# A change to a kernel

A Trainium2 kernel in Tile. Each change is traced through the code before it is run; then its result is given, and at the end why.

## The inputs

From the reference program:

~~~python
D_MODEL = 1024
BATCH = 1
SEQ = 256
DEPTH = 1
N_META = 16
BLOCK = 128
WINDOW = 128
ATTN_PAD = BLOCK - N_META
ATTN_WIDTH = D_MODEL // 2
HEAD_DIM = 64
N_Q_HEADS = ATTN_WIDTH // HEAD_DIM
N_KV_HEADS = 2
GQA = N_Q_HEADS // N_KV_HEADS
KV_WIDTH = N_KV_HEADS * HEAD_DIM
SSM_WIDTH = D_MODEL - ATTN_WIDTH
SSM_CH = 16
SSM_GROUPS = SSM_WIDTH // SSM_CH
SSM_STATE = 64
DT_MIN = 0.001
DT_MAX = 0.1
IN_WIDTH = ATTN_WIDTH + 2 * KV_WIDTH + SSM_WIDTH
PEER_HEADS = 8
PEER_N_KEYS = 128
PEER_EXPERTS = PEER_N_KEYS * PEER_N_KEYS
PEER_TOPK = 16
PEER_DK = 256
PEER_HALF = PEER_DK // 2
PEER_CHUNK = 256
NORM_EPS = 1e-6
MASK_VALUE = -1e30
DEPTH_2 = 2
A_HEADS = D_MODEL // (2 * HEAD_DIM)
B_HEADS = D_MODEL // (4 * HEAD_DIM)
C_HEADS = D_MODEL // (2 * HEAD_DIM)
D_HEADS = D_MODEL // (2 * HEAD_DIM)
D_KV_HEADS = D_HEADS // 4
A_W = A_HEADS * HEAD_DIM
B_W = B_HEADS * 2 * HEAD_DIM
C_W = C_HEADS * HEAD_DIM
D_W = D_HEADS * HEAD_DIM
D_KV_W = D_KV_HEADS * HEAD_DIM
MOBA_TOPK = 3
def setup_inputs(seed=0):
    out = dict(first_inputs(seed))
    for name, value in second_inputs(seed + 1).items():
        if name != "x":
            out[name + "_2"] = value
    return out
def setup_inputs(seed=0):
    import zlib
    import numpy as np
    out = dict(_drawn_inputs(seed))
    spreads = {}
    factors = {'q_norm_g': 3.518,
     'k_norm_g': 3.047,
     'attn_sinks': 38.056,
     'ssm_a_re': 8.0,
     'ssm_glu_b': 5.324,
     'attn_out_g': 3.241,
     'ssm_out_g': 3.164,
     'norm2_g': 3.062,
     'qkn_e_2': 6.618,
     'lam_e_2': 3.998,
     'subln_e_2': 4.211,
     'ln_o_2': 3.708,
     'qkn_o_2': 8.0,
     'phi_pe_2': 7.138}
    for name, (base, spread) in spreads.items():
        noise = np.random.default_rng([zlib.crc32(name.encode()), seed]).standard_normal(out[name].shape)
        drawn = base * np.exp(spread * noise) if base else spread * noise
        out[name] = jnp.asarray(drawn.astype(out[name].dtype))
    for name, factor in factors.items():
        out[name] = (out[name] * factor).astype(out[name].dtype)
    return out
~~~

## The kernel

This version passes the check below. Parts that the changes do not touch are left out, as marked.

~~~python
import math
from contextlib import ExitStack
import numpy as np
import concourse.bass as bass
import concourse.tile as tile
from concourse import mybir
import concourse._compat as _compat
def _quiet(msg, *args, **kwargs):
    pass
_compat.warn_once_per_call_stack = _quiet
_compat.log.warn_once_per_call_stack = _quiet
FT = mybir.dt.float32
# ... lines 13 to 16 left out
OP = mybir.AluOpType
AX = mybir.AxisListType
T = 256
L = 272
# ... lines 21 to 27 left out
QPERM = [0, 4, 1, 5, 2, 6, 3, 7]
# ... lines 29 to 31 left out
def _cols(table, spec):
    off = 0
    for name, n in spec:
        table[name] = (off, off + n)
        off += n
    return off
NPKA = _cols(PKA, [("are", 16), ("aim", 16), ("ldt", 16), ("n1g", 8), ("pow", 7)])
NPK1 = _cols(PK1, [("bre", 256), ("bim", 256), ("cre", 256), ("cim", 256), ("dk", 64), ("glub", 4), ("ag", 4), ("sg", 4),
                   ("qg", 1), ("kg", 1), ("sink", 8), ("m0", 144), ("m1", 272)])
# ... lines 41 to 47 stand in the diff
    def __init__(self, nc, wpool, spool, jobs, bufs, ahead):
        self.nc, self.wpool, self.spool, self.bufs, self.ahead = nc, wpool, spool, bufs, ahead
        self.units = []
        for ap, n, eng in jobs:
            for i in range(ap.shape[1]):
                self.units += [(ap[:, i, q * n:(q + 1) * n], n, eng[(2 * i + q) % len(eng)]) for q in range(2)]
        self.loaded = []
# ... lines 55 to 57 left out
        self.more = None
    def widen(self, pool, n):
        self.more = (pool, n, len(self.cut))
        self.ahead += n
    def load(self, upto):
        while len(self.loaded) <= min(upto, len(self.units) - 1):
            ap, n, _ = self.units[len(self.loaded)]
            t = self.wpool.tile([128, 1024], FT, tag="w", name="w")[:, :n]
            self.issued.append(self.nc.sync.dma_start(t, ap))
            self.loaded.append(t)
    def fill(self):
        while len(self.cut) < min(self.taken + 1 + self.ahead, len(self.units)):
# ... lines 70 to 76 left out
            Lo = pool.tile([128, 1024], FR, tag="L", name="Lo")[:, :n]
            self.last = self.nc.scalar.copy(H, self.loaded[u])
            eng.tensor_sub(Lo, self.loaded[u], H.bitcast(FT))
            self.cut.append((H, Lo))
# ... lines 81 to 84 left out
class Flow:
# ... lines 86 to 89 left out
    def later(self, steps, fn):
        self.due.append([steps, fn])
# ... lines 92 to 118 left out
    def spend(self, t):
        while t > 0:
            d = next(self.bg, None)
            if d is None:
# ... lines 123 to 133 left out
SJ = 8
SC = L // SJ
def first_half(c):
    nc, tc, A = c.nc, c.tc, c.A
    V, G = nc.vector, nc.gpsimd
    f = Flow(c)
    with ExitStack() as ctx:
        one = ctx.enter_context(tc.tile_pool(name="b1", bufs=1, reuse_waits="tile"))
        pin = tc.tile_pool(name="b1in", bufs=1, side="right", reuse_waits="tile")
        inp = pin.__enter__()
        pa = one.tile([128, NPKA], FT, name="pka")
# ... lines 145 to 149 left out
        nc.sync.dma_start(c.cstt, A["cst"])
        c.feed.load(1)
        pk = one.tile([128, NPK1], FT, name="pk1")
        nc.sync.dma_start(pk, A["pk1"])
        c.feed.load(4)
        def P1(n):
            if n in PKA:
                a, b = PKA[n]
                return pa[:, a:b]
            a, b = PK1[n]
            return pk[:, a:b]
        x = c.h
        ssm = Ssm(c, one, P1)
# ... lines 163 to 166 left out
        hH = inp.tile([128, 8, L], FR, name="hH")
        hL = inp.tile([128, 8, L], FR, name="hL")
# ... lines 169 to 174 left out
        nc.scalar.activation(mt, mt, AF.Copy, scale=r[:16, 2:3])
        def turn(k):
            p = c.psum("m")
            nc.tensor.transpose(p[:, 0:16], mt[:, k * 128:(k + 1) * 128], c.ident[:16, :16])
            for th in range(2):
                nc.tensor.transpose(p[:, 16 + th * 128:144 + th * 128], xs[th][:, k * 128:(k + 1) * 128], c.ident)
            g = P1("n1g")[:, k:k + 1]
            c.turned = nc.scalar.activation(hH[:, k], p[:, :L], AF.Copy, scale=g)
            c.split = V.scalar_tensor_tensor(hL[:, k], p[:, :L], g, hH[:, k].bitcast(FT), op0=OP.mult, op1=OP.subtract)
# ... lines 184 to 186 left out
        for q in range(4):
            H, Lo = c.feed.take()
            for k2 in range(2):
                k = 2 * q + k2
                for ct in range(4):
                    s = slice(k2 * 512 + ct * 128, k2 * 512 + (ct + 1) * 128)
                    c.mm3(up[ct][:, :L], H[:, s], Lo[:, s], hH[:, k], hL[:, k], k == 0, k == 7)
# ... lines 194 to 200 left out
        vr = one.tile([128, 2, 128], FT, name="vr")
        vb = one.tile([128, 2, 4, 64], FT, name="vb")
        kT = one.tile([128, L], FT, name="kT")
        qT = one.tile([128, 4, T], FT, name="qT")
# ... lines 205 to 292 left out
        def attention():
# ... lines 294 to 297 left out
            with tc.tile_pool(name="b1a", bufs=1, side="right", reuse_waits="tile") as work:
# ... lines 299 to 301 left out
                for th in range(2):
                    nk = 144 + 128 * th
                    S = work.tile([128, 8, L], FT, tag="S", name="S", bufs=2)
                    st = work.tile([128, 4, 8], FT, tag="st", name="st", bufs=2)
                    for h in range(8):
# ... lines 307 to 309 left out
                        V.tensor_tensor_reduce(out=S[:, h, :nk], in0=sp[:, :nk], in1=P1("m1" if th else "m0"), scale=1.0,
                                               scalar=P1("sink")[:, h:h + 1], op0=OP.add, op1=OP.max, accum_out=st[:, 0, h:h + 1])
# ... lines 312 to 314 left out
                    V.tensor_tensor(st[:, 2], P1("sink"), st[:, 1], op=OP.add)
                    nc.scalar.activation(st[:, 2], st[:, 2], AF.Exp)
                    for h in range(8):
                        nc.scalar.activation(S[:, h, :nk], S[:, h, :nk], AF.Exp, bias=st[:, 1, h:h + 1], accum_out=st[:, 3, h:h + 1])
# ... lines 319 to 321 left out
                    nc.scalar.copy(Pm, S[:, :, 0:16])
                    ready.append((S, st, Pm))
                f.mark("exps")
                c.weighed = []
                for th in range(2):
                    S, st, Pm = ready[th]
                    jobs = [(Pm.rearrange("p h m -> p (h m)"), None)]
                    jobs += [(S[:, h, 16 + 128 * kb:144 + 128 * kb], (h, kb)) for h in range(8) for kb in range(th + 1)]
                    o = c.psum("o")
                    prev = None
                    for j0 in list(range(0, len(jobs), 4)) + [None]:
                        nxt = None
                        if j0 is not None:
                            p = c.psum("m")
                            grp = jobs[j0:j0 + 4]
                            for n, (ap, _) in enumerate(grp):
                                c.weighed.append(nc.tensor.transpose(p[:, n * 128:(n + 1) * 128], ap, c.ident))
                            PT = work.tile([128, 512], FT, tag="PT", name="PT", bufs=2)
                            nc.scalar.copy(PT[:, :len(grp) * 128], p[:, :len(grp) * 128])
                            nxt = (grp, PT)
                            yield 109 * len(grp)
                        if prev:
                            for n, (_, hk) in enumerate(prev[0]):
                                lhs = prev[1][:, n * 128:(n + 1) * 128]
                                if hk is None:
# ... lines 347 to 350 left out
                                nc.tensor.matmul(o[:, h * 64:(h + 1) * 64], lhs, vr[:, kb, b:b + 64],
                                                 start=False, stop=True, skip_group_check=True)
                            yield 214 * len(prev[0])
                        prev = nxt
                    V.tensor_tensor(by_head(attn[:, th]), by_head(o), st[:, 3, :, None].to_broadcast([128, 8, 64]), op=OP.mult)
                    nc.scalar.activation(S[:, 0:2].rearrange("p a b -> p (a b)")[:, :512], attn[:, th], AF.Square, accum_out=ass[:, th:th + 1])
# ... lines 357 to 360 left out
                for k in range(4):
                    p = c.psum("m")
                    for th in range(2):
                        nc.tensor.transpose(p[:, th * 128:(th + 1) * 128], attn[:, th, k * 128:(k + 1) * 128], c.ident)
                    nc.scalar.activation(aH[:, k], p[:, :T], AF.Copy, scale=P1("ag")[:, k:k + 1])
                    V.scalar_tensor_tensor(aL[:, k], p[:, :T], P1("ag")[:, k:k + 1], aH[:, k].bitcast(FT), op0=OP.mult, op1=OP.subtract)
                    yield 220
                yield from out_part(aH, aL, ar)
# ... lines 369 to 371 left out
        work = ctx.enter_context(tc.tile_pool(name="b1g", bufs=1, side="right", reuse_waits="tile"))
        zH, zL, zr = ssm_glu(c, work, P1, ssm.zT, res["glu"])
        for _ in out_part(zH, zL, zr, "pm"):
            pass
class Ssm:
    def __init__(self, c, one, P1):
        self.c, self.nc, self.one, self.P1 = c, c.nc, one, P1
        self.V = c.nc.vector
    def temp(self, name, i):
        return self.one.tile([128, 2304], FT, tag="t%d" % i, name=name)
    def product(self, re, im, a, b, t, E=None, behind=None):
# ... lines 383 to 385 left out
        for op in ops if behind is not None else ():
            self.c.after(op, behind)
        E.tensor_tensor(re, re, t[0], op=OP.subtract)
        return E.tensor_tensor(im, im, t[1], op=OP.add)
    def angles(self):
        nc, V, P1, one = self.nc, self.V, self.P1, self.one
        small = lambda n: one.tile([128, 16], FT, name=n)
        dt, self.ar, th = small("dt"), small("ar"), small("th")
        nc.scalar.activation(dt, P1("ldt"), AF.Exp)
        V.tensor_tensor(th, P1("aim"), dt, op=OP.mult)
        V.tensor_tensor(self.ar, P1("are"), dt, op=OP.mult)
        self.mag = one.tile([128, 2, 16], FT, name="mag")
        nc.scalar.activation(self.mag[:, 0], self.ar, AF.Exp)
        nc.scalar.activation(self.mag[:, 1], self.ar, AF.Exp, scale=float(SJ))
        flat = lambda t: t.rearrange("p n j -> p (n j)")
        ang, kk, s2, s1, pc = (one.tile([128, 7, 16], FT, name="pw%d" % i) for i in range(5))
        V.tensor_tensor(ang, th[:, None, :].to_broadcast([128, 7, 16]), P1("pow")[:, :, None].to_broadcast([128, 7, 16]), op=OP.mult)
# ... lines 403 to 405 left out
        V.tensor_scalar(kk, kk, MAGIC_ROUND, None, op0=OP.subtract)
# ... lines 407 to 410 left out
        nc.scalar.activation(s2, ang, AF.Sin, scale=0.5)
        V.tensor_tensor(s2, s2, s2, op=OP.mult)
        V.tensor_scalar(pcf, s2, -2.0, 1.0, op0=OP.mult, op1=OP.add)
    def coefficients(self):
        nc, V, P1, one = self.nc, self.V, self.P1, self.one
        self.A = A = one.tile([128, 2, 16, SJ + 1], FT, name="A")
        t2 = one.tile([128, 2, 16, 4], FT, name="At")
# ... lines 418 to 421 left out
        for n in (1, 2, 4):
            w = lambda z, k: A[:, z, :, k]
            bc = lambda z: A[:, z, :, n:n + 1].to_broadcast([128, 16, n])
            new = slice(n + 1, 2 * n + 1)
            self.product(A[:, 0, :, new], A[:, 1, :, new], [A[:, z, :, 1:n + 1] for z in range(2)], [bc(z) for z in range(2)],
                         [t2[:, z, :, :n] for z in range(2)])
        nr, den, t0, t1, cr, ci = (one.tile([128, 16], FT, name="c%d" % i) for i in range(6))
        ni = A[:, 1, :, 1]
        V.tensor_scalar(nr, A[:, 0, :, 1], -1.0, None, op0=OP.add)
        V.tensor_tensor(den, P1("are"), P1("are"), op=OP.mult)
        V.tensor_tensor(t0, P1("aim"), P1("aim"), op=OP.mult)
        V.tensor_tensor(den, den, t0, op=OP.add)
        V.reciprocal(den, den)
        V.tensor_tensor(t0, nr, P1("are"), op=OP.mult)
        V.tensor_tensor(t1, ni, P1("aim"), op=OP.mult)
        V.tensor_tensor(cr, t0, t1, op=OP.add)
        V.tensor_tensor(cr, cr, den, op=OP.mult)
        V.tensor_tensor(t0, ni, P1("are"), op=OP.mult)
        V.tensor_tensor(t1, nr, P1("aim"), op=OP.mult)
        V.tensor_tensor(ci, t0, t1, op=OP.subtract)
        V.tensor_tensor(ci, ci, den, op=OP.mult)
        self.c12 = cr, ci
    def powers(self):
        nc, c, V, P1, one, A = self.nc, self.c, self.V, self.P1, self.one, self.A
        cr, ci = self.c12
        bre, bim = (P1(n).rearrange("p (j q) -> p j q", j=16) for n in ("bre", "bim"))
        self.pre = one.tile([128, 4096], FT, tag="T", name="pre")
# ... lines 449 to 453 left out
        self.bd = [one.tile([128, 16, 2, 16], FT, name="bd%d" % i) for i in range(2)]
        for z in range(2):
            nc.gpsimd.memset(self.bd[z], 0.0)
            for g in range(2):
                r = slice(64 * g, 64 * g + 64)
                nc.scalar.copy(self.bd[z][r, :, g], bb[z][r])
        shape = [128, 16, SJ, 16]
        cut = lambda t: t[:, :16 * SJ * 16].rearrange("p (j m q) -> p j m q", j=16, m=SJ)
        self.W = [self.temp("W", z) for z in range(2)]
        t = [self.temp("tw", 2 + z) for z in range(2)]
        self.wdone = self.product(cut(self.W[0]), cut(self.W[1]), [A[:, z, :, :SJ, None].to_broadcast(shape) for z in range(2)],
                     [bb[z][:, :, None, :].to_broadcast(shape) for z in range(2)], [cut(x) for x in t])
    def enter(self, up):
        nc, c, one = self.nc, self.c, self.one
        uP = one.tile([128, 4 * L], FT, tag="uP", name="uP").rearrange("p (a j c) -> p a j c", a=4, j=SJ)
        self.U = U = one.tile([128, 32, SC], FT, name="U")
# ... lines 470 to 475 stand in the diff
            self.had = [nc.sync.dma_start(U[16 * m:16 * m + 16], src[:, j])]
    def maps(self):
        nc, c, V, P1, one = self.nc, self.c, self.V, self.P1, self.one
        self.WT = [self.temp("WT", 2 + z)[:, :2048].rearrange("p (j n) -> p j n", j=16) for z in range(2)]
        for z in range(2):
            for i in range(4):
                p = c.psum("m")
                for k in range(4):
                    nc.tensor.transpose(p[:, k * 128:(k + 1) * 128], self.W[z][:, (4 * i + k) * 128:(4 * i + k + 1) * 128], c.ident)
                nc.scalar.copy(self.WT[z][:, 4 * i:4 * i + 4].rearrange("p a b -> p (a b)"), p)
    def tables(self):
        nc, c, V, one = self.nc, self.c, self.V, self.one
        G = nc.gpsimd
        self.R = R = one.tile([128, 2, 16, SC], FT, name="R")
# ... lines 490 to 492 left out
        for i in range(6):
            n = 2 ** i
            k = min(n, SC - n)
            self.product(R[:, 0, :, n:n + k], R[:, 1, :, n:n + k], [R[:, z, :, :k] for z in range(2)],
                         [self.cs[z][:, 1 + i, :, None].to_broadcast([128, 16, k]) for z in range(2)], [t[:, z, :, :k] for z in range(2)], E=G)
        self.mags = one.tile([128, 16, SC], FT, name="mags")
        nc.scalar.copy(self.mags, self.mag[:, 1, :, None].to_broadcast([128, 16, SC]))
        V.memset(self.mags[:, :, 0:1], 0.0)
    def outputs(self):
        nc, c, V, P1, one = self.nc, self.c, self.V, self.P1, self.one
        A = self.A
        shape = [128, 16, SJ + 1, 16]
        self.G = [one.tile(shape, FT, name="G%d" % z) for z in range(2)]
        C = [P1(n).rearrange("p (j q) -> p j q", j=16)[:, :, None, :].to_broadcast(shape) for n in ("cre", "cim")]
        a = [A[:, z, :, :, None].to_broadcast(shape) for z in range(2)]
        t = [self.temp("tg", z).rearrange("p (j m q) -> p j m q", j=16, q=16) for z in range(2)]
        for op in (V.tensor_tensor(self.G[0], C[0], a[0], op=OP.mult), V.tensor_tensor(t[0], C[1], a[1], op=OP.mult)):
            c.after(op, c.kept)
        V.tensor_tensor(self.G[0], self.G[0], t[0], op=OP.subtract)
# ... lines 512 to 521 stand in the diff
            o = p[q:q + 32, (j // 4) * 128:(j // 4) * 128 + 128]
            for z in range(2):
                m = nc.tensor.matmul(o, self.bd[z][:, j].rearrange("p a b -> p (a b)"), self.G[z][:, j, :SJ].rearrange("p a b -> p (a b)"),
                                     start=(z == 0 and j < 4), stop=(z == 1), tile_position=(0, q), skip_group_check=True)
# ... lines 526 to 544 stand in the diff
                p = c.psum("b")
                for j in range(j0, j0 + n):
                    left = nc.tensor.matmul(p[:, (j - j0) * 2 * SC:(j - j0 + 1) * 2 * SC], self.WT[z][:, j],
                                     self.U[:, 2 * j:2 * j + 2].rearrange("p g c -> p (g c)"), start=True, stop=True)
                v = p[:, :n * 2 * SC].rearrange("p (j g c) -> p j g c", j=n, g=2)
                for g in range(2):
                    r = slice(64 * g, 64 * g + 64)
# ... lines 552 to 557 stand in the diff
        m1, m2 = room("m1", 1), room("m2", 2)
        V.tensor_tensor(m1, st, both(0), op=OP.mult)
        V.tensor_tensor(m2, st, both(1), op=OP.mult)
        V.tensor_tensor(m1[:, 0], m1[:, 0], m2[:, 1], op=OP.add)
        V.tensor_tensor(m1[:, 1], m1[:, 1], m2[:, 0], op=OP.subtract)
        yield 2000
        sc = room("sc", 3)
# ... lines 565 to 568 left out
        V.tensor_tensor(m1, sc, both(0), op=OP.mult)
        V.tensor_tensor(m2, sc, both(1), op=OP.mult)
        t = self.temp("S", 2)
        S = [t[:, 1024 * z:1024 * z + 1024].rearrange("p (j g c) -> p j g c", j=16, g=2) for z in range(2)]
        for z in range(2):
            nc.gpsimd.memset(S[z], 0.0)
            for g in range(2):
# ... lines 576 to 582 stand in the diff
                                    zero[:, None, :].to_broadcast([128, 2, 2048]))
        yield 2000
        zc = self.temp("zc", 3)[:, :2048].rearrange("p (h i j q) -> p h i j q", h=2, i=SJ, j=8)
# ... lines 586 to 620 stand in the diff
            c.after(m, self.ylast)
        for k in range(4):
            for co in range(4):
                m = nc.tensor.matmul(acc[co // 2][:, co % 2 * T:co % 2 * T + T], glu()[:, k * 512 + co * 128:k * 512 + (co + 1) * 128], self.zT[:, k],
                                     start=(k == 0 and co % 2 == 0), stop=(k == 3), skip_group_check=True)
                if k == 0:
                    if co % 2:
                        c.after(m, first)
# ... lines 629 to 632 left out
def ssm_glu(c, work, P1, zT, glu):
    nc = c.nc
    V = nc.vector
    hb = work.tile([128, 4], FT, name="hb")
    V.tensor_scalar(hb, P1("glub"), 0.5, None, op0=OP.mult)
# ... lines 638 to 642 left out
    for co in range(4):
        t = work.tile([128, T], FT, tag="y", name="tg", bufs=2)
        nc.scalar.activation(t, glu[co // 2][:, co % 2 * T:co % 2 * T + T], AF.Tanh, bias=hb[:, co:co + 1], scale=0.5)
        cut = lambda x: x.rearrange("p (i c) -> p i c", i=SJ)
        V.scalar_tensor_tensor(z2[:, co].rearrange("p (c i) -> p i c", i=SJ), cut(t), 1.0, cut(zT[:, co]), op0=OP.add, op1=OP.mult)
        nc.scalar.activation(zH[:, co], z2[:, co], AF.Copy, scale=P1("sg")[:, co:co + 1])
        V.scalar_tensor_tensor(zL[:, co], z2[:, co], P1("sg")[:, co:co + 1], zH[:, co].bitcast(FT), op0=OP.mult, op1=OP.subtract)
        sq = work.tile([128, T], FT, tag="sqz", name="sqz", bufs=4)
        V.tensor_tensor(sq, z2[:, co], z2[:, co], op=OP.mult)
        sqs.append(sq)
    for co, sq in enumerate(sqs):
        for th in range(2):
            nc.tensor.matmul(ps[th][:, 0:1], sq[:, th * 128:(th + 1) * 128], c.cst("ones"), start=(co == 0), stop=(co == 3))
# ... lines 656 to 660 left out
    V.tensor_scalar(zh, zr, 0.5, None, op0=OP.mult)
    return zH, zL, zh
def rows_T(c, h, g, xH, xL):
    nc = c.nc
    for k in range(8):
        p = c.psum()
        for th in range(2):
            nc.tensor.transpose(p[:, th * 128:(th + 1) * 128], h[:, th, k * 128:(k + 1) * 128], c.ident)
        nc.scalar.activation(xH[:, k], p[:, :T], AF.Copy, scale=g[:, k:k + 1])
# ... lines 670 to 674 left out
def peer(c, raw, xH, xL, refill):
    nc, tc, A = c.nc, c.tc, c.A
    V, G = nc.vector, nc.gpsimd
    with ExitStack() as ctx:
# ... lines 679 to 681 left out
        at = [NB * T]
# ... lines 683 to 694 left out
        for n in range(4):
            qp = [c.psum() for _ in range(4)]
            for q in range(4):
                H, Lo = c.feed.take()
                for k2 in range(2):
                    k = 2 * q + k2
                    for ct in range(4):
                        s = slice(k2 * 512 + ct * 128, k2 * 512 + ct * 128 + 128)
                        c.mm3(qp[ct][:, :T], H[:, s], Lo[:, s], hH[:, k], hL[:, k], k == 0, k == 7)
                pk.spend(n)
            if n == 1:
                for th in range(2):
                    nc.scalar.activation(h[:, th], h[:, th], AF.Copy, scale=c.hr[:, th:th + 1])
                rows_T(c, h, c.cst("g2"), xH, xL)
            for ct in range(4):
                j = 4 * n + ct
                nc.scalar.copy(qT[j // 8][:, j % 8], qp[ct][:, :T])
# ... lines 712 to 716 left out
        c.sent.append(pw.tile([128, 2, 32], FT, name="sent3", bufs=1))
# ... lines 718 to 721 left out
        for blk in range(NB):
            H, Lo = c.feed.take()
            p = c.psum()
            for k in range(8):
                s = slice(k * 128, k * 128 + 128)
# ... lines 727 to 739 left out
            if not pk.sends and not fetched:
                fetched = True
                for i in range(8):
                    b = slice(16 * i, 16 * i + 16)
                    pk.wait(nc.gpsimd.dma_start(act[:, b, 128:], c.wscr[:, b]).ins, pk.last)
            want = min(128 // GT, -(-(blk + 1 - first) * (128 // GT) // (GATED - first)))
            while len(built) < min(want + 1, 128 // GT):
                built.append(pick(c, pw, len(built), sel, wT))
# ... lines 748 to 753 left out
        pw = ctx.enter_context(tc.tile_pool(name="pv", bufs=3, reuse_waits="tile"))
        def back(blk):
            ga = pw.tile([128, 2, T], FT, tag="ga", name="ga", bufs=4)
            backs.append(nc.sync.dma_start(ga, c.ascr[blk // AB][:, blk % AB:blk % AB + 2]))
# ... lines 758 to 765 left out
        def mm(w, th, last):
            aH, aL, H, Lo, first = w
            s = slice(th * 128, th * 128 + 128)
# ... lines 769 to 772 left out
        for blk in range(NB):
            if blk % 2 == 0:
                ga = raws.pop(0)
                if blk + 4 < NB:
                    raws.append(back(blk + 4))
            H, Lo = c.feed.take()
            src = act[:, blk]
            V.tensor_tensor(src, ga[:, blk % 2], src, op=OP.mult)
# ... lines 781 to 800 left out
    V.max(out=v[:, 0:8], in_=s)
    V.max_index(i[:, 0:8], v[:, 0:8], s)
    V.match_replace(out=tmp, in_to_replace=v[:, 0:8], in_values=s, imm_value=-3.0e38)
    V.max(out=v[:, 8:16], in_=tmp)
# ... lines 805 to 837 left out
        nc, V = c.nc, c.nc.vector
# ... lines 839 to 903 left out
            V.tensor_scalar(self.sent(n).bitcast(U32)[:, 1], self.code[:, 128 + 32 * n:160 + 32 * n], 128.0, c.cst("tok"), op0=OP.mult, op1=OP.add)
# ... lines 905 to 927 left out
    nc, V = c.nc, c.nc.vector
# ... lines 929 to 937 left out
    nc, V = c.nc, c.nc.vector
# ... lines 939 to 960 left out
class Layer(Flow):
# ... lines 962 to 989 left out
    def mm(self, ps, th, k, H, Lo, k2, n, first, last, src=None):
# ... lines 991 to 1013 left out
    def heads(self, t, g, scale, mark):
        c, nc, r = self.c, self.nc, self.r
        V = nc.vector
        def done(ps):
# ... lines 1018 to 1026 left out
            def turn():
                for th in range(2):
# ... lines 1029 to 1031 left out
                    src, dst = p.rearrange("p (k t) -> p k t", k=4), t[:, :, th * 128:(th + 1) * 128]
# ... lines 1033 to 1056 left out
    def mix_T(self, o, g, th):
# ... lines 1058 to 1063 left out
        src, d = p.rearrange("p (k t) -> p k t", k=4), slice(th * 128, th * 128 + 128)
        mH, mL = self.mH[:, 4 * o:4 * o + 4, d], self.mL[:, 4 * o:4 * o + 4, d]
        nc.scalar.activation(mH, src, AF.Copy, scale=g)
        nc.vector.scalar_tensor_tensor(mL, src, g, mH.bitcast(FT), op0=OP.mult, op1=OP.subtract)
        self.mark("mixed%d%d" % (o, th))
    def add(self, ps, n, th, out=None):
# ... lines 1070 to 1101 left out
    def scores(self, th, q, k, bias, off=0, front=None):
        c, nc = self.c, self.nc
        V = nc.vector
        nk = 128 * (th + 1)
        ts = slice(th * 128, th * 128 + 128)
        S = self.pool.tile([128, 8, T], FT, tag="S", name="S", bufs=2)
# ... lines 1108 to 1120 left out
    def last(self, jobs, v, z, have_v, have_z):
# ... lines 1122 to 1127 left out
        for th in range(2):
            S, st = ready[th]
# ... lines 1130 to 1156 left out
    nc, V = c.nc, c.nc.vector
# ... lines 1158 to 1172 left out
def even(c):
    nc, tc, A = c.nc, c.tc, c.A
    V, G = nc.vector, nc.gpsimd
    with tc.tile_pool(name="ev", bufs=1, reuse_waits="tile") as pool:
# ... lines 1177 to 1191 left out
        def fg():
            yield "bk"
            ready = []
            for th in range(2):
                nk = 128 * (th + 1)
                S, st = y.scores(th, half(qb), half(kb_), lambda h: bias_c[:, h | 1])
# ... lines 1198 to 1208 left out
            for th in range(2):
                S, st, inv = ready[th]
# ... lines 1211 to 1231 left out
def odd(c, out):
    nc, tc, A = c.nc, c.tc, c.A
    V, G = nc.vector, nc.gpsimd
    with tc.tile_pool(name="od", bufs=1, reuse_waits="tile") as pool:
# ... lines 1236 to 1253 left out
        def windows(ps):
# ... lines 1255 to 1261 left out
            src = lambda z, th: raw[:, th, 256:384] if z == 0 else kw[:, th, 0]
# ... lines 1263 to 1283 left out
        def fg():
# ... lines 1285 to 1290 left out
            def ahead(i):
# ... lines 1292 to 1300 left out
                S, st = y.scores(th, half(qd), lambda h: k[64 * (h % 2):64 * (h % 2) + 64], lambda h: bias_c[:, QPERM[h]], 16 * (1 - z),
                                 lambda h, p: V.tensor_tensor(sc[:, h], p, bias[:, h], op=OP.add))
                V.tensor_tensor(st[:, 4], st[:, 3], gh(th, 1 + z), op=OP.mult)
                for h in range(8):
                    V.tensor_scalar(S[:, h, :nk], S[:, h, :nk], st[:, 4, h:h + 1], None, op0=OP.mult)
                if z == 0:
                    cmp_weights(y, sc, gh(th, 0))
                ready[i] = S, sc
            yield from compress(y, XS, w1, gg, kT[0], vbd)
# ... lines 1310 to 1313 left out
            for i in range(4):
# ... lines 1315 to 1317 left out
                S, sc = ready[i]
# ... lines 1319 to 1322 left out
                yield from y.weigh(jobs + [(S[:, h, 128 * kb:128 * kb + 128], val[z](h, kb), o[:, h * 64:h * 64 + 64], False)
# ... lines 1324 to 1328 left out
            yield from y.last([(th, half(qc), half(kc), lambda h: bias_c[:, h]) for th in range(2)], vc, zc, "cv", "cz")
# ... lines 1330 to 1334 left out
    V = nc.vector
# ... lines 1336 to 1346 left out
def blocks(y, raw):
    c, nc, pool = y.c, y.nc, y.pool
    V, G = nc.vector, nc.gpsimd
    X, XS = [], []
    for z in range(2):
        p = c.psum("m")
        for th in range(2):
            nc.tensor.transpose(p[:, th * 128:(th + 1) * 128], raw[:, th, z * 128:(z + 1) * 128], c.ident)
# ... lines 1355 to 1362 left out
        X.append(x)
    yield 2 * STEP
    for z in range(2):
# ... lines 1366 to 1372 left out
        XS.append(xs)
    return XS
def compress(y, XS, w1, gg, kT, vbd):
    c, nc, pool = y.c, y.nc, y.pool
    V = nc.vector
    ph = c.psum("m")
    for z in range(2):
        for n in range(16):
            q = 32 * (n % 4)
            nc.tensor.matmul(ph[q:q + 32, z * 128:(z + 1) * 128], XS[z][:, n], w1[z][:, n * 128:(n + 1) * 128], start=(n < 4), stop=(n >= 12),
                             tile_position=(0, q), skip_group_check=True)
    hp = pool.tile([128, 512], FT, tag="PT", name="hp", bufs=3)[:, :256]
    nc.scalar.copy(hp, ph[:, :256])
    yield STEP
    pt = c.psum("m")
    for z in range(2):
        nc.tensor.transpose(pt[:, z * 128:(z + 1) * 128], hp[:, z * 128:(z + 1) * 128], c.ident)
# ... lines 1390 to 1396 left out
    nc.scalar.activation(h2, h1, AF.Tanh, scale=0.5)
    V.scalar_tensor_tensor(h2, h2, 1.0, h1, op0=OP.add, op1=OP.mult)
    V.tensor_scalar(h2, h2, 0.5, None, op0=OP.mult)
# ... lines 1400 to 1415 left out
    V.tensor_tensor(vbd, p[:, None, :64].to_broadcast([128, 8, 64]), c.cst("bd")[:, :, None].to_broadcast([128, 8, 64]), op=OP.mult)
    yield 2 * STEP
    p2 = c.psum("m")
    nc.tensor.transpose(p2[:, :16], kr, c.ident[:16, :16])
    nc.scalar.activation(kT[:, :16], p2[:, :16], AF.Copy, scale=gg[:, 1:2])
def body(tc, A, out):
# ... lines 1422 to 1424 left out
    with ExitStack() as ctx:
        cpool = ctx.enter_context(tc.tile_pool(name="cst", bufs=1))
# ... lines 1427 to 1430 left out
        cst = cpool.tile([128, NCST], FT, name="cstt")
        c.cstt = cst
        def cget(n):
            a, b = CST[n]
            return cst[:, a:b]
        c.cst = cget
        c.ident = cget("ident")
# ... lines 1438 to 1442 left out
        c.flip = 0
        def evac(dst, src):
            c.flip ^= 1
            if c.flip:
                nc.vector.tensor_copy(dst, src)
            else:
# ... lines 1449 to 1455 stand in the diff
        def raw(pool, ap, tag=None):
            c.nraw += 1
            t = pool.tile([128, 2048], FT, tag=tag or "raw%d" % c.nraw, name="raw%d" % c.nraw)
            nc.sync.dma_start(t, ap)
            return t
        def after(b, a):
            tc.add_manual_dep(b.ins, a.ins.name, mybir.DependencyInfo(mybir.DependencyClass.NoSync, mybir.DependencyReason.DATA), reason="order")
        c.after = after
# ... lines 1464 to 1481 left out
                V.tensor_tensor(t[:, 1], y, y, op=OP.mult)
                V.tensor_tensor(t[:, 1], t[:, 1], t[:, 0], op=OP.mult)
                V.scalar_tensor_tensor(t[:, 2 + i % 2], t[:, 1], 1.5, y, op0=OP.add, op1=OP.mult)
                y = t[:, 2 + i % 2]
            return y
        c.rstd = rstd
# ... lines 1488 to 1494 stand in the diff
            c.h = ph.tile([128, 2, D], FT, name="h")
            psum = banks("psa", p=2, y=1, o=1, m=2, b=2)
            first_half(c)
            psum.__exit__(None, None, None)
            psum = banks("psb", ps=8)
            nc.sync.dma_start(hscr, c.h)
# ... lines 1501 to 1509 left out
            rows_T(c, c.h, cget("g2"), hH, hL)
            with tc.tile_pool(name="hs", bufs=1, reuse_waits="tile") as hp:
# ... lines 1512 to 1517 left out
        def refill(behind):
# ... lines 1519 to 1523 left out
            for m in (nc.sync.dma_start(pk2, A["pk2"]), nc.sync.dma_start(c.x, hscr)):
                after(m, behind)
# ... lines 1526 to 1533 left out
        psum = banks("psc", pr=4, o=1, m=3)
# ... lines 1535 to 1538 left out
def layout(inp):
    f = np.float32
    g = {n: np.asarray(v) for n, v in inp.items()}
    def chunks(w):
        k = w.shape[0] // 128
        return w.reshape(k, 128, -1).transpose(1, 0, 2).reshape(128, -1, 2048)
    A = {}
    A["x"] = g["x"][0]
    A["meta"] = g["meta_tokens"]
    w = g["w_in"][0]
    qp = np.concatenate([np.arange(64 * h, 64 * h + 64) for h in QPERM])
    A["wq"] = chunks(w[:, :512][:, qp])
# ... lines 1551 to 1557 stand in the diff
    def states(a):
        return a.reshape(16, 128).T
    def rep(v):
        return np.broadcast_to(v.reshape(1, -1), (128, v.size))
    def col(v, k):
        return v.reshape(k, 128).T
    A["pka"] = np.concatenate([states(g["ssm_a_re"][0]), states(g["ssm_a_im"][0]), states(np.repeat(g["ssm_log_dt"][0][:, None], 64, 1)),
                               col(g["norm1_g"][0], 8), rep(np.array([1, 8, 16, 32, 64, 128, 256], f))], 1)
    dk = np.zeros((8, 16, 4, 16), f)
    for p in range(16):
        dk[:, p, :, p] = g["ssm_d"][0].reshape(4, 8, 16)[:, :, p].T
    dk = dk.reshape(128, 64)
    p1 = [g["ssm_b_re"][0].reshape(16, 128, 16).transpose(1, 0, 2).reshape(128, 256),
          g["ssm_b_im"][0].reshape(16, 128, 16).transpose(1, 0, 2).reshape(128, 256),
          g["ssm_c_re"][0].transpose(0, 2, 1).reshape(16, 128, 16).transpose(1, 0, 2).reshape(128, 256),
          g["ssm_c_im"][0].transpose(0, 2, 1).reshape(16, 128, 16).transpose(1, 0, 2).reshape(128, 256),
          dk, col(g["ssm_glu_b"][0][cp], 4), col(g["attn_out_g"][0][qp], 4), col(g["ssm_out_g"][0][cp], 4),
# ... lines 1575 to 1577 left out
    A["keys"] = g["peer_sub_keys"][0].reshape(16, 128, 128).transpose(2, 0, 1).reshape(128, 1, 2048)
    A["ut"] = g["peer_u"][0].reshape(128, 64, 2, 8, 128).transpose(4, 1, 2, 3, 0).reshape(128, 64, 2048)
    A["pv"] = g["peer_v"][0].reshape(128, 64, 2, 1024).transpose(0, 1, 2, 3).reshape(128, 64, 2048)
    i, j = np.arange(128)[:, None], np.arange(128)[None]
    z = np.zeros((128, 16), f)
    causal = np.where(j <= i, 0.0, NEG).astype(f)
# ... lines 1584 to 1590 stand in the diff
    A["we"] = np.concatenate([chunks(w[:, 512 * n:512 * n + 512]) for n in (4, 5, 6, 0, 1, 2, 7, 3)], 1)
    w = g["w_out_e_2"][0]
    w = np.concatenate([w[512:], w[:512]], 0)
    A["woe"] = np.concatenate([chunks(w[r:r + 512, n:n + 512]) for r in (0, 512) for n in (0, 512)], 1)
    w = g["w_in_o_2"][0]
    gp = np.concatenate([np.arange(3 * h, 3 * h + 3) for h in QPERM])
# ... lines 1597 to 1600 left out
    A["wog"] = t.reshape(8, 128, 280).transpose(1, 0, 2).reshape(128, 2, 1120)
# ... lines 1602 to 1604 left out
    A["phi1"] = g["phi_w1_2"][0].reshape(2, 16, 128, 128).transpose(2, 0, 1, 3).reshape(128, 2, 2048)
    dist = (128 + i - np.arange(256)[None]).astype(np.float64)
    slope = 2.0 ** -np.arange(1.0, 9.0)
    cnt = ((dist >= 0) & (dist <= 128)).astype(f) + ((dist >= 0) & (dist % 4 == 0)) + ((dist >= 0) & (dist % 16 == 0))
# ... lines 1609 to 1611 left out
    A["bias"] = np.stack([ba, bc], 1).astype(f).reshape(128, 2, 2048)
    q = np.arange(256).reshape(2, 128).T[:, :, None, None]
    n = np.arange(16)[None, None, None]
    end = 16 * n + 31
    cb = np.where((end <= q) & (n < 15), -slope[QPERM][None, None, :, None] * (q - end), NEG).astype(f).reshape(128, 256)
    def two(a):
        return np.concatenate([a, a], 1).T
    p2 = [two(g["qkn_e_2"][0]), two(g["qkn_o_2"][0]), rep(g["lam_e_2"][0]), g["subln_e_2"][0][:, None],
          col(g["ln_e_2"][0], 8), col(g["ln_o_2"][0], 8),
          g["phi_pe_2"][0].reshape(2, 16, 128).transpose(2, 0, 1).reshape(128, 32),
          g["phi_w2_2"][0].transpose(1, 0, 2).reshape(128, 128), cb, np.ones((128, 1), f), np.full((128, 1), 0.5, f)]
    A["pk2"] = np.ascontiguousarray(np.concatenate(p2, 1))
    return {n: np.ascontiguousarray(v) for n, v in A.items()}
def kernel(**inputs):
    import concourse.bacc as bacc
    from concourse.bass_utils import run_bass_kernel_spmd
    arrays = layout(inputs)
    nc = bacc.Bacc("TRN2", target_bir_lowering=False, num_devices=1)
    A = {n: nc.dram_tensor("in_" + n, a.shape, FT, kind="ExternalInput").ap() for n, a in arrays.items()}
# ... lines 1631 to 1634 left out
    return r.results[0]["out_0"].reshape(1, T, D)
~~~

## The check

Each version is built for the chip and then run in the instruction-level simulator with its race detector on. The run must end, and the outputs must be finite and agree with the reference within bounds. A version can fail by a data race, a semaphore race, a deadlock, NaN or inf, wrong values, a read of memory that it has not written, or a refusal by the build. The simulator fills memory that was never written with NaN and refuses most reads of bytes that still belong to an earlier tile. Tile gives a tile its slot at its first write; tiles of one tag take their slots in the order in which the code first writes them, while other ready work may be reordered; a deadlock over slots is found when the kernel is built. The race detector takes semaphore waits and drains, with what follows from them, as order. Queue order serves between TensorE's matmuls and transposes, except in the row-tile case below; on another engine it does not order a compute instruction's write after an earlier compute instruction's read, whatever the distance. It also counts as data races, when nothing orders them, two engines on one PSUM bank and 32-partition quadrant, reads included; two matmuls from different row tiles of one tiling mode into one bank and quadrant; and two Pool instructions in which different Q7 cores both read or both write the same 16 partitions, the cores being counted from each operand's start partition. A wait on an engine's compute instruction covers its earlier compute instructions. Most reads of SBUF or PSUM bytes last written under another tensor's name are refused, padding included.

## Change 1, to the kernel above

~~~diff
--- before.py
+++ after.py
@@ -41,7 +41,7 @@
 NPK2 = _cols(PK2, [("qe", 4), ("qo", 6), ("lam", 256), ("subln", 1), ("lne", 8), ("lno", 8), ("pe", 32), ("phi2", 128),
                    ("cb", 256), ("one", 1), ("half", 1)])
 CST = {}
-NCST = _cols(CST, [("ident", 128), ("iota", 128), ("bd", 8), ("ones", 1), ("g2", 8), ("tok", 1)])
+NCST = _cols(CST, [("ident", 128), ("iota", 128), ("bd", 8), ("ones", 1), ("g2", 8), ("tok", 1), ("gm", 2)])
 class Ctx:
     pass
 class Feed:
@@ -470,6 +470,7 @@
         for ct in range(4):
             nc.scalar.copy(uP[:, ct].rearrange("p j c -> p c j"), up[ct][:, :L].rearrange("p (c j) -> p c j", j=SJ))
             nc.sync.dma_start(c.udr[ct * 128:(ct + 1) * 128], uP[:, ct])
+        self.uP = uP
         src = c.udr.rearrange("(g q) j c -> q j g c", q=16)
         for j in range(SJ):
             m = SJ - 1 - j
@@ -512,10 +513,15 @@
         c.after(V.tensor_tensor(self.G[1], C[0], a[1], op=OP.mult), c.kept)
         V.tensor_tensor(t[1], C[1], a[0], op=OP.mult)
         V.scalar_tensor_tensor(self.G[1], self.G[1], -1.0, t[1], op0=OP.mult, op1=OP.subtract)
+    def apart(self):
+        nc, c = self.nc, self.c
+        self.Ub = self.one.tile([128, 4096], FT, tag="T", name="Ub")[:, :4 * SJ * 64].rearrange("p (a j g c) -> p a j g c", a=4, j=SJ, g=2)
+        for g in range(2):
+            nc.scalar.activation(self.Ub[:, :, :, g].rearrange("p a j c -> p (a j) c"), self.uP[:, :, :, 2:].rearrange("p a j c -> p (a j) c"),
+                                 AF.Copy, scale=c.cst("gm")[:, g:g + 1])
     def response(self, left):
         nc, c, V, P1, one = self.nc, self.c, self.V, self.P1, self.one
-        K = one.tile([128, 4 * L], FT, tag="uP", name="K")[:, :4 * (2 * SJ - 1) * 16].rearrange("p (a m q) -> p a m q", a=4, q=16)
-        V.memset(K[:, :, :SJ - 1], 0.0)
+        self.K = K = one.tile([128, 4 * L], FT, tag="uP", name="K")[:, :4 * SJ * 16].rearrange("p (a m q) -> p a m q", a=4, q=16)
         p = c.psum("m")
         for j in range(16):
             q = 32 * (j % 4)
@@ -526,19 +532,29 @@
                 c.after(m, last if z or j else left)
                 last = m
         p4 = p.rearrange("p (a m q) -> p a m q", a=4, m=SJ)
-        V.tensor_tensor(K[:, :, SJ - 1], p4[:, :, 0], P1("dk").rearrange("p (a q) -> p a q", a=4), op=OP.add)
-        nc.scalar.copy(K[:, :, SJ:], p4[:, :, 1:])
-        nc.sync.dma_start(c.kdr.rearrange("(a p) n -> p a n", p=128), K.rearrange("p a m q -> p a (m q)"))
-        self.T = one.tile([128, 4096], FT, tag="T", name="T").rearrange("p (g n) -> p g n", g=32)
-        src = c.kdr.rearrange("(g q) n -> q g n", q=16)
-        for m in range(SJ):
-            t = nc.sync.dma_start(self.T[16 * m:16 * m + 16], src[:, :, 16 * m:16 * m + 128])
-        self.had.append(t)
+        V.tensor_tensor(K[:, :, 0], p4[:, :, 0], P1("dk").rearrange("p (a q) -> p a q", a=4), op=OP.add)
+        nc.scalar.copy(K[:, :, 1:], p4[:, :, 1:])
+    def own(self):
+        nc, c = self.nc, self.c
+        self.y = [c.psum(t) for t in "ybbo"]
+        prev = None
+        for a in range(4):
+            for s in range(SJ):
+                for b, y in enumerate(self.y):
+                    r = slice(32 * b, 32 * b + 32)
+                    m = nc.tensor.matmul(y[0:64, 128 * a + 16 * s:128 * a + 128], self.Ub[r, a, s].rearrange("p g c -> p (g c)"),
+                                         self.K[r, a, :SJ - s].rearrange("p m q -> p (m q)"), start=(a == 0 and s == 0), stop=False,
+                                         tile_position=(32 * b, 0), skip_group_check=True)
+                    if prev is not None:
+                        c.after(m, prev)
+                    prev = m
+            yield 0
     def run(self, glu, out):
         nc, c, V, one = self.nc, self.c, self.V, self.one
         yield 8000
         self.maps()
         self.outputs()
+        self.apart()
         st = self.temp("s", 0)[:, :2 * 16 * SC].rearrange("p (z j c) -> p z j c", z=2, j=16)
         for j0, n in ((0, 6), (6, 5), (11, 5)):
             for z in range(2):
@@ -552,6 +568,7 @@
                     nc.scalar.copy(st[r, z, j0:j0 + n], v[r, :, g])
             yield 0
         self.response(left)
+        yield from self.own()
         flat = lambda t: t.rearrange("p j c -> p (j c)")
         both = lambda z: self.R[:, None, z].to_broadcast([128, 2, 16, SC])
         room = lambda n, i: self.temp(n, i)[:, :2 * 16 * SC].rearrange("p (z j c) -> p z j c", z=2, j=16)
@@ -576,7 +593,6 @@
                 r = slice(64 * g, 64 * g + 64)
                 V.tensor_tensor(S[z][r, :, g], m1[r, z, :, 1:SC - 1], m2[r, 1 - z, :, 1:SC - 1], op=(OP.subtract, OP.add)[z])
         zero = self.temp("zero", 1)[:, :2048]
-        nc.gpsimd.tensor_copy(zero[:, :4], self.T[:, :, 0][:, :4])
         nc.gpsimd.memset(zero, 0.0)
         for i in range(4):
             nc.gpsimd.dma_start(c.wscr[:, 32 * i:32 * i + 32].rearrange("p b t -> p (b t)").rearrange("p (a n) -> p a n", n=2048),
@@ -586,35 +602,26 @@
         self.zT = self.temp("zT", 0)[:, :4 * T].rearrange("p (a t) -> p a t", a=4)
         n = SC - 2
         for b in range(4):
-            y = c.psum("yb"[b % 2])
-            prev = None
-            for jj in range(4):
-                j = 4 * b + jj
-                o = slice(128 * jj, 128 * jj + 128)
-                for g in range(2):
-                    q = 32 * g
-                    m = nc.tensor.matmul(y[q:q + 32, o], self.U[:, 2 * j + g, 2:], self.T[:, 2 * j + g], start=(jj == 0), stop=False,
-                                         tile_position=(0, q), skip_group_check=True)
-                    if prev is not None:
-                        c.after(m, prev)
-                    prev = m
+            y = self.y[b]
+            for a in range(4):
+                j = 4 * a + b
                 for z in range(2):
-                    m = nc.tensor.matmul(y[0:64, o], S[z][:, j].rearrange("p g c -> p (g c)"), self.G[z][:, j, 1:].rearrange("p a b -> p (a b)"),
-                                         start=False, stop=(z == 1), skip_group_check=True)
+                    m = nc.tensor.matmul(y[0:64, 128 * a:128 * a + 128], S[z][:, j].rearrange("p g c -> p (g c)"),
+                                         self.G[z][:, j, 1:].rearrange("p a b -> p (a b)"), start=False, stop=(z == 1), skip_group_check=True)
             self.ylast = m
             h, j0 = b // 2, 4 * (b % 2)
             nc.scalar.activation(zc[0:64, h, :, j0:j0 + 4].rearrange("p i j q -> p j i q"),
                                      y[0:64].rearrange("p (j i q) -> p j i q", j=4, i=SJ), AF.Gelu)
             yield 500
         for h in range(2):
-            p = c.psum("by"[h])
+            p = c.psum("y")
             for i in range(SJ):
                 nc.tensor.transpose(p[:, 64 * i:64 * i + 64], zc[0:64, h, i].rearrange("p j q -> p (j q)"), c.ident[:64, :64])
             V.tensor_copy(self.zT[:, 2 * h:2 * h + 2].rearrange("p g (i c) -> p g i c", i=SJ), p.rearrange("p (i g c) -> p g i c", i=SJ, g=2))
         yield "exps"
         acc = [c.psum("b") for _ in range(2)]
         yield 1500
-        for u, i in [(10, 0)] + [(u, 1) for u in range(11, 15)]:
+        for u, i in [(10, 0)]:
             if u < len(c.feed.issued):
                 c.after(c.feed.issued[u], self.had[i])
         for m in c.weighed:
@@ -1449,7 +1456,7 @@
                 nc.scalar.copy(dst, src)
         c.evac = evac
         P, V = nc.gpsimd, nc.vector
-        LE = [P, P, V]
+        LE = [V]
         jobs = [(A["wu"], 1024, [P]), (A["wkv"], 1024, [V]), (A["wq"], 1024, [V]), (A["wo"], 1024, [V]), (A["wqy"], 1024, [V]),
                 (A["ut"], 1024, [V]), (A["pv"], 1024, [V]), (A["we"], 1024, LE), (A["woe"], 1024, LE), (A["wod"][:, :2], 1024, LE),
                 (A["wog"], 560, LE), (A["wod"][:, 2:], 1024, LE), (A["woo"], 1024, LE)]
@@ -1488,7 +1495,6 @@
         c.small = small
         c.hscr = hscr = tc.dram_tile([128, 2, D], FT, name="hscr")
         c.udr = tc.dram_tile([512, SJ, SC], FT, name="udr")
-        c.kdr = tc.dram_tile([512, (2 * SJ - 1) * 16], FT, name="kdr")
         c.ascr = [tc.dram_tile([128, AB, T], FT, name="ascr%d" % i) for i in range(NB // AB)]
         c.wscr = tc.dram_tile([128, NB, 128], FT, name="wscr")
         with tc.tile_pool(name="ph", bufs=1, reuse_waits="tile") as ph:
@@ -1551,7 +1557,7 @@
     A["wkv"] = chunks(w[:, 512:768])
     A["wu"] = chunks(w[:, 768:])
     wo = g["w_out"][0]
-    cp = np.arange(512).reshape(2, 8, 2, 16).transpose(0, 2, 1, 3).reshape(-1)
+    cp = np.arange(512).reshape(4, 2, 2, 2, 16).transpose(1, 3, 2, 0, 4).reshape(-1)
     wo = np.concatenate([wo[:512][qp], wo[512:][cp]], 0)
     A["wo"] = np.concatenate([chunks(wo[r:r + 512, n:n + 512]) for r in (0, 512) for n in (0, 512)], 1)
     A["glu"] = chunks(g["ssm_glu_w"][0][cp][:, cp])
@@ -1584,7 +1590,8 @@
     prev = np.where(j > i, 0.0, NEG).astype(f)
     cst = [np.eye(128, dtype=f), np.broadcast_to(np.arange(128, dtype=f)[None], (128, 128)),
            (i // 16 == np.arange(8)[None]).astype(f),
-           np.ones((128, 1), f), col(g["norm2_g"][0], 8), np.arange(128, dtype=f)[:, None]]
+           np.ones((128, 1), f), col(g["norm2_g"][0], 8), np.arange(128, dtype=f)[:, None],
+           (i // 16 % 2 == np.arange(2)[None]).astype(f)]
     A["pk1"] = np.concatenate(p1 + [z, causal, z, prev, causal], 1)
     A["cst"] = np.ascontiguousarray(np.concatenate(cst, 1))
     w = g["w_in_e_2"][0]
~~~

### Trace

1. The diff, hunk by hunk.
- `CST` gains "gm", 2 columns.
- `enter` keeps `self.uP`, the tag "uP" tile viewed [128, 4, 8, 34].
- New `apart`: tile `Ub`, tag "T", viewed [128, 4, 8, 2, 32], written by two ScalarE activations from `uP[:, :, :, 2:]`.
- `response`: `K` (tag "uP") shrinks to [128, 4, 8, 16]. The memset, the `kdr` round trip, tile `T` and `self.had.append(t)` go.
- New `own`: four PSUM tiles from tags y, b, b, o, and 128 row-tiled matmuls.
- `run` calls `apart` after `outputs`, and `own` after `response`.
- The GpSimd copy `zero[:, :4] <- self.T` goes.
- Output loop: uses `self.y[b]`, `j = 4 * a + b`; the transposes use tag "y" only; the `c.after` edges on `self.had[1]` go.
- `LE = [V]`; `kdr` removed; `cp` reordered; host column for "gm".

2. Values, index by index. `uP[p, a]` holds channel 128a + p, so its group is 8a + p//16. Rows 32b..32b+31 hold groups 8a+2b and 8a+2b+1, which is pair j = 4a + b. In `response`, q = 32(j%4) and column block j//4 put pair j at rows 32b, block a. These agree. "gm" is `i // 16 % 2 == g`, so `Ub[r, a, s]` as (g c) gives 64 output partitions with the other group's rows scaled by zero. Input step s lands at columns 16s onward with lags 0..7-s, so output step i gets lag i-s. At s=0 the width is 128 on both sides; at s=7 the output `128a+112:128a+128` has 16 columns and `K[r, a, :1]` has 16.

3. `cp`. Bank b holds (a, i, q), and `zc[:, h, i, j0+a]` has b = 2h + b0, j0 = 4·b0. After the transpose, partitions are (b0, a, q) and the `zT` chunk is 2h+g. The source channel is 128a + 64h + 32·b0 + 16g + q, which is the reshape (a, h, b0, g, q). `transpose(1, 3, 2, 0, 4)` gives (h, g, b0, a, q). The orders match.

4. `apart` operands. `uP[:, :, :, 2:]` merges (a j): a steps 272 = 8·34, so the merge is uniform. On `Ub`, a steps 512 = 8·64, also uniform. `uP` is written in full in `enter` by `nc.scalar.copy(uP[:, ct]...)` over all 272 columns, so the zero scale meets finite data. `Ub` uses all 2048 viewed columns, written by g=0 and g=1. The scale is an fp32 [128, 1] SBUF column.

5. SBUF tags, pool b1 with bufs=1. `Ub` follows `pre` in tag "T"; `pre` is made in `powers`, and its readers are partly left out. `K` follows `uP`; `apart` reads `uP` before `response` first writes `K` in code order, so K's slot waits on two activations that need nothing from K. No cycle there.

6. Written-bits. `start=True` only at a=0, s=0 of each bank, on `y[0:64, 0:128]`. The Trainium skill, "PSUM — Partial Sum Buffer", says this clears the bits over the whole bank on the quadrants written, here 0 and 1. For a=1, s=0 (columns 128:256) the bits are clear and the matmul overwrites; s=1..7 accumulate. The chain `c.after(m, prev)` keeps that order. All 512 columns of partitions 0..63 are written before the Gelu reads `y[0:64]`.

7. Row tiles inside `own`. Tile b sits at `(32 * b, 0)`, matching operand rows `r`, and writes `self.y[b]` alone. Four live tiles mean four banks, so no two row tiles meet in one bank. The later `S`·`G` matmuls contract over 128 partitions, another tiling mode, and queue order serves.

8. Row tiles against neighbours. `response` writes an "m" bank at `(0, q)`. Earlier owners of the b banks are the full-array matmuls into `c.psum("b")`, whose ScalarE readers release the slot before `own` writes. The o bank's other printed user, attention's `o`, contracts over 128 partitions. No same-mode pair from different row tiles appears on one bank.

9. Slots: `banks("psa", p=2, y=1, o=1, m=2, b=2)`. `own` takes y, both b and the single o. Tag y: `self.y[0]` is released after the b=0 Gelu, then `p` for h=0, then h=1. The h=1 tile waits on the h=0 `V.tensor_copy`, which is earlier. The h=0 transposes read `zc` from banks 0 and 1. Tag b: `acc` comes after the Gelus of b=1 and b=2. Both chains run forward.

10. Tag o is now shared with `attention`: `o = c.psum("o")` per th. Does either side hold it while the other waits? `self.y[3]` is made at the start of `own`, and it is held until the b=3 Gelu. `run` reaches `yield "exps"` only after that Gelu. `attention` calls `f.mark("exps")` before its first `o`, and after the yield `run` reads `c.weighed`, which the same loop fills. Whether attention has passed its `o` loops before or during `own` depends on `Flow`, whose lines are left out.
- SSM first: attention's o waits for the b=3 Gelu. The SSM path up to there waits on `c.kept`, U, and m and b slots, and not on attention's o.
- Attention first: `self.y[3]` waits for the `V.tensor_tensor(by_head(attn...), by_head(o), ...)` release, and `c.after(m, self.ylast)` puts the transposes in `c.weighed`, which that release needs, behind `self.ylast`, a write of `self.y[3]`: a cycle.
- Interleaved, with o written first: attention's remaining "m" tiles come after `response`'s p in tag order, and p is released by its two readers, which do not need o. `own` stalls at b=3, and the same edges close the same cycle.
- Interleaved, with `y[3]` first: the SSM takes no m tile between `own` and the Gelu.
The two orders with `y[3]` first close no cycle in the printed lines.

11. Two engines on `p4` in `response`: VectorE reads `p4[:, :, 0]` and ScalarE reads `p4[:, :, 1:]`, one bank of one tile. Tile serialises same-bank pairs of two engines within a tensor.

12. Removed blocks. `self.had` now has one entry and only index 0 is used in `[(10, 0)]`. The copy from `T` only delayed the memset of `zero`; `zero` gets tag t1's slot after the readers of `m2` release it, and the DMAs read what the memset wrote. The K memset covered columns that no longer exist; `K[:, :, 0]` and `K[:, :, 1:]` cover the 512 columns read. Other uses of `kdr` or `self.T` are not printed. `LE = [V]` moves `tensor_sub` to VectorE, with `% len(eng)` equal to 0; the wu job and V jobs write the same `Lo` type.

13. Weighing. Indices, written-bits and operands close. The riskiest new access is the four row-tiled streams in `own`, closed by `self.y = [c.psum(t) for t in "ybbo"]`, one bank per row tile. The leading residual risk is a slot deadlock over the single o bank, which depends on the unseen interleaving; a row-tile race on a reused bank ranks next. The forecast is a pass.

Verdict before the run: it passes the check (chance of passing: 66 in 100).

### Result

The version passed the check. It also gave the right result on a Trainium2 chip.

## Why change 1 passed

A near version failed with a data race:

~~~text
PsumBankConflict: PSUM bank conflict (core 0): PE WRITE(y_762) and the earlier PE WRITE(y_762) both use PSUM bank 0, partitions 0-31, and nothing orders them: the earlier instruction is PE instruction #348 and engine PE is only synchronized with PE instructions through #339. PSUM collision: two Tensor Engine matmuls from different row tiles (stationary operands at SBUF partitions 0 and 32, tiling mode 32x64) write the same PSUM bank quadrant (partitions 0-63 and 0-63) without ordering. The PE array runs different row tiles of one tiling mode concurrently; on trn2 this is NRT error 1004 (PSUM_COLLISION) at 4 or more fp32 columns per matmul and silently wrong sums at 1-2 columns.
[cut]
~~~

From that version to this one (the hunks that bear on the fault; 2 others are left out):

~~~diff
--- before.py
+++ after.py
@@ -538,12 +538,12 @@
         nc, c = self.nc, self.c
         self.y = [c.psum(t) for t in "ybbo"]
-        for b, y in enumerate(self.y):
-            prev = None
-            for jj in range(4):
-                r = slice(32 * jj, 32 * jj + 32)
-                for s in range(SJ):
-                    m = nc.tensor.matmul(y[0:64, 128 * jj + 16 * s:128 * jj + 128], self.Ub[r, b, s].rearrange("p g c -> p (g c)"),
-                                         self.K[r, b, :SJ - s].rearrange("p m q -> p (m q)"), start=(jj == 0 and s == 0), stop=False,
-                                         tile_position=(32 * jj, 0), skip_group_check=True)
+        prev = None
+        for a in range(4):
+            for s in range(SJ):
+                for b, y in enumerate(self.y):
+                    r = slice(32 * b, 32 * b + 32)
+                    m = nc.tensor.matmul(y[0:64, 128 * a + 16 * s:128 * a + 128], self.Ub[r, a, s].rearrange("p g c -> p (g c)"),
+                                         self.K[r, a, :SJ - s].rearrange("p m q -> p (m q)"), start=(a == 0 and s == 0), stop=False,
+                                         tile_position=(32 * b, 0), skip_group_check=True)
                     if prev is not None:
                         c.after(m, prev)
~~~

The easiest place to break was `own`, where four row tiles of one tiling mode write PSUM. The rule comes from the Trainium skill, "PSUM — Partial Sum Buffer": different row tiles may not use one bank at the same time, and software must keep them apart. The message states the same rule.

In this version the index b picks both the tile, `tile_position=(32 * b, 0)`, and the bank, `for b, y in enumerate(self.y)`. With `self.y = [c.psum(t) for t in "ybbo"]` each of the four banks receives its 32 matmuls from one row tile.

The near version had the same four tiles but looped `for jj in range(4)` inside one `y`, with `tile_position=(32 * jj, 0)`. The message names `y_762` twice, stationary partitions 0 and 32, mode 32x64, partitions 0-63. Among the printed writers of a `y` tile, only a jj=0 matmul and a jj=1 matmul of `own` fit these partitions and this mode. Their columns are disjoint (within 0:128 and within 128:256), but the conflict goes by bank and quadrant. `c.after(m, prev)` is a `NoSync` edge: it fixes queue order and adds no wait. The message gives the chip's behaviour as error 1004 at these widths of 16 to 128 columns; no chip run of the near version is shown.

The trace in hindsight. The forecast was right. Step 7 decided it: row tile b writes `self.y[b]` alone. Step 13 credited the "ybbo" line, which also stands in the near version; the protection needs that line together with one index b for bank and `tile_position`, as step 7 traced.

Step 10 rested on left-out `Flow` lines, step 5 on left-out readers of `pre`, step 8 on the left-out `hk is None` branch of the matmuls into `o`, step 12 on unprinted uses of `kdr` and `self.T`. The result settles these: no slot deadlock over tag o, no row-tile conflict reported on a reused bank, and correct values also on a chip.

To carry over. When a change adds row-tiled matmuls, list for each PSUM bank and quadrant the row positions that write it in one tiling mode, and check that one row tile alone writes it, as where one loop index selects both the row tile and the bank, or that a wait or an explicit drain comes between two row tiles of that mode. Disjoint columns and a `NoSync` ordering edge do not separate two row tiles of one tiling mode on one bank and quadrant.
